# A change to a kernel

A Trainium2 kernel in Tile for eight cores. Each change is traced through the code before it is run; then its result is given, and at the end why.

## The inputs

From the reference program:

~~~python
D_MODEL = 1024
BATCH = 1
SEQ = 256
DEPTH = 2
ATTN_HEADS = 8
ATTN_HEAD_DIM = 64
ATTN_WIDTH = ATTN_HEADS * ATTN_HEAD_DIM
POOL_WINDOWS = (2, 4, 8, 16)
POOL_GROUPS = len(POOL_WINDOWS)
POOL_GROUP_DIM = 64
POOL_WIDTH = POOL_GROUPS * POOL_GROUP_DIM
SSM_GROUPS = 16
SSM_GROUP_DIM = 16
SSM_STATE = 64
SSM_WIDTH = SSM_GROUPS * SSM_GROUP_DIM
MIX_WIDTH = ATTN_WIDTH + POOL_WIDTH + SSM_WIDTH
Q_BLOCK = 128
Q_OFF = 0
K_OFF = Q_OFF + ATTN_WIDTH
V_OFF = K_OFF + ATTN_WIDTH
F_OFF = V_OFF + ATTN_WIDTH
P_OFF = F_OFF + ATTN_HEADS
S_OFF = P_OFF + POOL_WIDTH
N_IN = S_OFF + SSM_WIDTH
FFN_DIM = 2816
N_EXPERTS = 8
TOP_K = 2
EXPERT_DIM = 3584
N_DENSE = (DEPTH + 1) // 2
N_MOE = DEPTH // 2
RMS_EPS = 1e-6
DT_MIN = 1e-3
DT_MAX = 1e-1
NEG_INF = -1e30
kernel_name = "hybrid_fox_pool_s5_moe_trunk"
~~~

The reference program's inputs, by name, type and shape, before any split over the cores:

~~~text
x: bfloat16 [1, 256, 1024]
norm_mix_pre: bfloat16 [2, 1024]
norm_mix_post: bfloat16 [2, 1024]
norm_ffn_pre: bfloat16 [2, 1024]
norm_ffn_post: bfloat16 [2, 1024]
w_in: bfloat16 [2, 1024, 2056]
b_forget: bfloat16 [2, 8]
pool_w: bfloat16 [2, 4, 64, 64]
pool_scale: bfloat16 [2, 256]
ssm_a_re: bfloat16 [2, 16, 64]
ssm_a_im: bfloat16 [2, 16, 64]
ssm_b_re: bfloat16 [2, 16, 64, 16]
ssm_b_im: bfloat16 [2, 16, 64, 16]
ssm_c_re: bfloat16 [2, 16, 16, 64]
ssm_c_im: bfloat16 [2, 16, 16, 64]
ssm_d: bfloat16 [2, 16, 16]
ssm_log_dt: bfloat16 [2, 16]
ssm_w_glu: bfloat16 [2, 256, 256]
ssm_b_glu: bfloat16 [2, 256]
branch_norm_attn: bfloat16 [2, 512]
branch_norm_pool: bfloat16 [2, 256]
branch_norm_ssm: bfloat16 [2, 256]
w_out: bfloat16 [2, 1024, 1024]
ffn_w_gate: bfloat16 [1, 1024, 2816]
ffn_w_up: bfloat16 [1, 1024, 2816]
ffn_w_down: bfloat16 [1, 2816, 1024]
moe_router: bfloat16 [1, 1024, 8]
moe_w_gate: bfloat16 [1, 8, 1024, 3584]
moe_w_up: bfloat16 [1, 8, 1024, 3584]
moe_w_down: bfloat16 [1, 8, 3584, 1024]
~~~

## The kernel

This version passes the check below. Parts that the changes do not touch are left out, as marked.

~~~python
from contextlib import ExitStack
import ml_dtypes
import numpy as np
import concourse.bass as bass
from concourse import mybir
from concourse.kernels.custom_comms.mesh import tile_mesh_alltoall_device
BF = mybir.dt.bfloat16
F16 = mybir.dt.float16
F32 = mybir.dt.float32
ACT = mybir.ActivationFunctionType
ALU = mybir.AluOpType
AX = mybir.AxisListType
GROUPS = [list(range(8))]
EIGHT = ("core_a", "core_b", "hbm")
PAIRS = ("core_a", "core_b")
EPS = 1e-6
MAGIC = 12582912.0
ET = mybir.EngineType
LNEXP = "natural_log_exp_and_others"
SYNC = mybir.DependencyInfo(mybir.DependencyClass.Sync, mybir.DependencyReason.DATA)
def input_shard_spec():
    return {
# ... lines 23 to 40 left out
def _const_bf16():
    p = np.arange(128)
    ident = np.eye(128)
    tri = (p[:, None] <= p[None, :]).astype(np.float64)
    mask = np.where(p[None, :] <= p[:, None], 0.0, -1e30)
    branch = np.where(p < 64, 0, np.where(p < 96, 1, 2))
    width = np.where(p < 64, 512.0, 256.0)
    bones = (branch[:, None] == branch[None, :]) / width[None, :]
    ones = np.ones((128, 128))
    return np.concatenate([ident, tri, ones, mask, bones, ones / 1024.0], axis=1).astype(ml_dtypes.bfloat16)
def _pool_tables():
    t = np.arange(256)
    out = []
    for w in (2, 4, 8, 16):
        cnt = np.minimum(t + 1.0, w)
        a = ((t[None, :] <= t[:, None]) & (t[None, :] > t[:, None] - w)) / cnt[:, None] - np.eye(256)
        at = a.T
        out.append(np.concatenate([at[:128, :], at[128:, 128:]], axis=1))
    return np.concatenate(out, axis=0).astype(np.float16)
def _core_tables():
    out = np.zeros((8, 128, 16), np.float32)
    for r in range(8):
        e = r // 2 * 2
        out[r, :, 0:e] = 1.0
        out[r, :, 8:8 + e + 1] = 1.0
    return out.reshape(8 * 128, 16)
def kernel(tc, ins, outs):
# ... lines 68 to 78 left out
    ):
        def psA():
            return pp.tile([128, 512], F32, tag="pa", bufs=4, name="pa")
        def psD():
            return pp.tile([128, 512], F32, tag="pd", bufs=4, name="pd")
        def four_banks(tag):
            return [pp.tile([128, 512], F32, tag=tag, bufs=4, name="bank") for _ in range(4)]
        def clear(t, eng):
            if eng is nc.vector:
                eng.memset(t[:], 0.0)
            else:
                eng.activation(out=t[:], in_=iota.unsqueeze(1).to_broadcast([128, 2, 256]), func=ACT.Copy, scale=0.0)
        class Carve:
            def __init__(self):
                self.t, self.off = ap.tile([128, 2944], F32, tag="S", name="scr"), 0
            def __call__(self, n, dtype):
                w = n if dtype == F32 else (n + 1) // 2
                w = (w + 7) // 8 * 8
                a = self.t[:, self.off:self.off + w]
                self.off += w
                assert self.off <= 2944, self.off
                return a if dtype == F32 else a.bitcast(dtype)
        in_flight, resume, wgu, wd, big = [], [], [], [], {}
        def bulk(dst, src):
            d = nc.sync.dma_start(out=dst, in_=src)
            if len(in_flight) >= 4:
                tc.add_manual_dep(d.ins, in_flight[-4].ins.name, SYNC, reason="few bulk loads in flight")
            if resume:
                tc.add_manual_dep(d.ins, resume.pop().ins.name, SYNC, reason="behind an exchange")
            in_flight.append(d)
        def win_pieces(w, l):
            src = ins["w_in"][l].rearrange("(k p) n -> p k n", p=128)
            yield w[:, :, 264:296], src[:, :, bass.ds(pid * 32 + 1800, 32)]
            yield w[:, :, 256:257], src[:, :, bass.ds(pid + 1536, 1)]
            for dst, off in ((128, pid * 64 + 1024), (192, (pid // 2) * 64 + 1544), (0, pid * 64), (64, pid * 64 + 512)):
                yield w[:, :, dst:dst + 64], src[:, :, bass.ds(off, 64)]
        def new_win():
            return wp.tile([128, 8, 512], BF, tag="win", name="win")
        def wout_pieces(l):
            w = big["wout"] = wp.tile([128, 8, 1024], BF, tag="wout", name="wout")
            src = ins["w_out"][l]
            for lo, hi, p0, p1 in ((0, 512, 0, 64), (512, 768, 64, 96), (768, 1024, 96, 128)):
                rows = src[lo:hi, :].rearrange("(r p) n -> p r n", p=p1 - p0)
                n = 128 // (p1 - p0)
                for h in range(0, 8, n):
                    yield w[p0:p1, h:h + n, :], rows[:, h:h + n, :]
        def ffn_pieces():
            ffn = wp.tile([128, 8704], BF, tag="ffnw", name="ffn")
# ... lines 127 to 137 left out
        def gu_pieces(c):
            pair = [wp.tile([128, 8, 512], BF, tag=f"{key}{c}", name=f"w{c}") for key in ("moe_w_gate", "moe_w_up")]
            wgu.append(pair)
            for w, key in zip(pair, ("moe_w_gate", "moe_w_up")):
                for e in range(2):
                    lo, hi = max(512 * c, 1792 * e), min(512 * (c + 1), 1792 * (e + 1))
                    if lo >= hi:
                        continue
                    src = ins[key][0, e].rearrange("(k p) n -> p k n", p=128)[:, :, lo - 1792 * e:hi - 1792 * e]
                    step = 2 if hi - lo == 512 else 4
                    for k in range(0, 8, step):
                        yield w[:, k:k + step, lo - 512 * c:hi - 512 * c], src[:, k:k + step, :]
        def wd_pieces():
            src = ins["moe_w_down"][0].rearrange("e (k p) n -> p (e k) n", p=128)
            for n, tag in ((8, "ffnw"), (8, "wout"), (8, "tab"), (4, "win")):
                w = wp.tile([128, n, 1024], BF, tag=tag, name="wd")
                wd.extend((w, k) for k in range(n))
            for h in range(2):
                for k in range(0, 28, 2):
                    w, i = wd[k]
                    yield w[:, i:i + 2, 512 * h:512 * (h + 1)], src[:, k:k + 2, 512 * h:512 * (h + 1)]
# ... lines 159 to 172 left out
        def pump(n, after=None):
            if after is not None:
                resume.append(nc.scalar.copy(out=tick[0:after.shape[0]], in_=after))
            for _ in range(n):
                piece = next(queue, None)
                if piece is not None:
                    bulk(*piece)
        tick = cp.tile([128, 1], F32, name="tick")
        TT = nc.vector.tensor_tensor
        PT = nc.gpsimd.tensor_tensor
        C0 = Carve()
        hall0 = ap.tile([128, 8, 256], F16, tag="h4", bufs=2, name="hall")
        first = ExitStack()
        def open_gather(hall):
            return tc.collective(replica_groups=GROUPS, shared_outs=[hall[:, 0:4, :], hall[:, 4:8, :]], sems=2)
# ... lines 188 to 190 left out
        cb = cp.tile([128, 768], BF, name="cb")
        nc.scalar.dma_start(out=cb[:, 0:128], in_=cb_d[:, 0:128])
        idh = cp.tile([128, 128], F16, name="idh")
        nc.vector.memset(idh[:], 0.0)
        prow = cp.tile([128, 128], BF, name="prow")
# ... lines 196 to 198 left out
        ci = cp.tile([128, 264], F32, name="ci")
# ... lines 200 to 205 left out
        tab = wp.tile([128, 4096], F32, tag="tab", name="tab")
        wglu = tab[:, 0:2048].bitcast(BF).rearrange("p (l r n) -> p l r n", l=2, r=8)
        tab_at = [2048]
        def intab(n, dtype):
            w = n if dtype == F32 else n // 2
            a = tab[:, tab_at[0]:tab_at[0] + w]
            tab_at[0] += (w + 7) // 8 * 8
            assert tab_at[0] <= 4096
            return a if dtype == F32 else a.bitcast(dtype)
        braw = intab(128, BF).rearrange("p (l n h) -> p l n h", l=2, n=2)
        craw = intab(512, BF)[0:32].rearrange("p (l n h) -> p l n h", l=2, n=2)
        nc.vector.memset(braw, 0.0)
        nc.vector.memset(craw, 0.0)
        sp = cp.tile([128, 2, 4], BF, name="sp")
        for g in range(2):
            nc.gpsimd.dma_start(out=sp[64 * g:64 * g + 64, :, 2:3], in_=ins["ssm_log_dt"][:, g:g + 1].partition_broadcast(64))
        for n, key in enumerate(("ssm_a_re", "ssm_a_im")):
            (nc.scalar if n else nc.gpsimd).dma_start(out=sp[:, :, n:n + 1], in_=ins[key].rearrange("l g (p o) -> (g p) l o", o=1))
        for n, sfx in enumerate(("re", "im")):
            for g in range(2):
# ... lines 226 to 234 left out
        core = cp.tile([128, 16], F32, name="core")
# ... lines 236 to 239 left out
        xT = ap.tile([128, 8, 32], F32, name="xT")
        for k in range(8):
            if k % 4 == 0:
                pt = pp.tile([128, 4, 32], BF, tag="pa", bufs=4, name="ptx")
# ... lines 244 to 246 left out
        epst = cp.tile([128, 1], F32, name="epst")
        nc.vector.memset(epst[:], EPS)
        par = cp.tile([128, 128], F32, name="par")
        def load_par(lo, hi):
            ptp = pp.tile([128, 128], BF, tag="pa", bufs=4, name="ptp")
            nc.tensor.transpose(ptp[:, 0:hi - lo], prow[lo:hi, :], identb[lo:hi, lo:hi])
            nc.vector.tensor_copy(out=par[:, lo:hi], in_=ptp[:, 0:hi - lo])
        def gvec(n, l):
            return par[:, n * 16 + l * 8:n * 16 + l * 8 + 8]
        nc.scalar.preload_act_table_set(LNEXP)
        load_par(0, 16)
        def stay_warm(n):
            t = psD()
            for _ in range(n):
                nc.tensor.matmul(t[:], identb, cb[:, 0:512], start=True, stop=True)
        def over_t(v):
            return v.unsqueeze(2).to_broadcast([v.shape[0], 8, 32])
        def over_k(v):
            return v.unsqueeze(1).to_broadcast([v.shape[0], 8, 32])
        HALF = (slice(0, 4), slice(4, 8))
        def half_k(v):
            return v.unsqueeze(1).to_broadcast([v.shape[0], 4, 32])
        def half_t(v):
            return v.unsqueeze(2).to_broadcast([v.shape[0], 4, 32])
        def new_sq():
            return ap.tile([128, 8, 32], BF, tag="sq", bufs=2, name="sq")
        def new_xg():
            return ap.tile([128, 8, 32], F32, tag="xg", bufs=1, name="xg")
        def mean_of(sq, lhsT, ss=None, h=(0, 1)):
            ss = psA() if ss is None else ss
            for k in range(4 * h[0], 4 * h[-1] + 4):
                nc.tensor.matmul(ss[:, 0:32], lhsT, sq[:, k, :], start=(k == 0), stop=(k == 7))
            return ss
        def scale_add(t, r, dst):
            for ks in HALF:
                TT(out=t[:, ks, :], in0=t[:, ks, :], in1=half_k(r[:]), op=ALU.mult)
            for ks in HALF:
                TT(out=dst[:, ks, :], in0=xT[:, ks, :], in1=t[:, ks, :], op=ALU.add)
        def rstd_of(ss):
            r = ap.tile([128, 32], F32, tag="rstd", bufs=2, name="rstd")
            nc.scalar.activation(out=r[:], in_=ss[:, 0:32], func=ACT.Ln, bias=epst[:, 0:1])
            nc.scalar.activation(out=r[:], in_=r[:], func=ACT.Exp, scale=-0.5)
            return r
        def prenorm_gather(n, l, n_pump):
            hall = ap.tile([128, 8, 256], F16, tag="h4", bufs=2, name="hall")
            with open_gather(hall) as cc:
                send_gather(cc, hall, n, l, n_pump)
            return hall[:]
        def send_gather(cc, hall, n, l, n_pump=0, warm=10):
# ... lines 296 to 303 left out
            h = ap.tile([128, 8, 32], F16, tag="hown", bufs=1, name="hown")
# ... lines 305 to 331 left out
        def small(out, in_):
            nc.sync.dma_start(out=out, in_=in_)
            pump(1)
        sd = cp.tile([128, 4], BF, name="sd")
# ... lines 336 to 339 left out
        pw = cp.tile([64, 2, 32], BF, name="pw")
# ... lines 341 to 353 left out
        router = cp.tile([128, 8, 10], BF, name="router")
        rrow = ap.tile([128, 2, 2, 256], BF, tag="sel", name="rrow")[0:8].rearrange("p a b c -> p (a b c)")
        small(out=rrow, in_=ins["moe_router"][0].rearrange("(k p) e -> k (p e)", p=128))
        pump(1)
        spf = cp.tile([128, 2, 4], F32, name="spf")
# ... lines 359 to 361 left out
        sv = cp.tile([128, 2, 16], F32, name="sv")
        def col(i, n=1):
            return sv[:, :, i:i + n]
        def ts(out, in0, a, b, op0, op1, eng=nc.vector):
            eng.tensor_scalar(out=out, in0=in0, scalar1=a, scalar2=b, op0=op0, op1=op1)
        are, aim = spf[:, :, 0:1], spf[:, :, 1:2]
# ... lines 368 to 375 left out
        ph1 = wp.tile([128, 2, 2, 256], F32, tag="moe_w_gate6", name="ph1")
# ... lines 377 to 414 left out
        def scaled_c():
            cr = sv[:, :, 8:9].to_broadcast([128, 2, 32])
            cim = sv[:, :, 9:10].to_broadcast([128, 2, 32])
            for n in range(2):
                PT(out=ctmp[:, :, n, :], in0=cc2[:, :, 1 - n, :], in1=cim, op=ALU.mult)
            for n in range(2):
                PT(out=cc2[:, :, n, :], in0=cc2[:, :, n, :], in1=cr, op=ALU.mult)
            PT(out=cT[:, :, 0, :], in0=cc2[:, :, 0, :], in1=ctmp[:, :, 0, :], op=ALU.subtract)
            PT(out=cc2[:, :, 1, :], in0=cc2[:, :, 1, :], in1=ctmp[:, :, 1, :], op=ALU.add)
            ts(cT[:, :, 2, :], cc2[:, :, 1, :], -1.0, 0.0, ALU.mult, ALU.add, nc.gpsimd)
            ts(cT[:, :, 1, :], cT[:, :, 0, :], -1.0, 0.0, ALU.mult, ALU.add, nc.gpsimd)
        bT = intab(512, BF)[0:32].rearrange("p (l n h) -> p l n h", l=2, n=2)
        cT = intab(192, F16).rearrange("p (l n h) -> p l n h", l=2, n=3)
        dd = cp.tile([32, 2, 32], BF, name="dd")
        sdf = cp.tile([128, 4], F32, name="sdf")
        nc.gpsimd.tensor_copy(out=idh[:], in_=identb)
        def params_rest():
            nc.gpsimd.tensor_copy(out=sdf[0:32, 0:2], in_=sd[0:32, 0:2])
            nc.gpsimd.tensor_copy(out=sdf[64:96, 2:4], in_=sd[64:96, 2:4])
            for l in range(2):
                ts(dd[:, l, :], identb[0:32, 0:32], sdf[0:32, l:l + 1], 0.0, ALU.mult, ALU.add, nc.gpsimd)
        def mixer(l, hT, win, n_pump):
            def tok(k, b):
                return hT[:, k, 128 * b:128 * (b + 1)]
            C = Carve()
            mine = ap.tile([128, 256], F16, tag="mine", name="mine")
            uT = C(256, F16)[0:32]
            p_u, p_tok, p_qk = psA(), psA(), psA()
            for ks in (range(4), range(4, 8)):
                for k in ks:
                    nc.tensor.matmul(p_u[0:32, 0:256], win[:, k, 264:296], hT[:, k, :], start=(k == 0), stop=(k == 7))
                if ks[0]:
                    (nc.scalar.copy if l else nc.vector.tensor_copy)(out=uT, in_=p_u[0:32, 0:256])
                if ks[0] and l == 0:
                    ptb = pp.tile([32, 4, 128], BF, tag="pa", bufs=4, name="ptb")
# ... lines 450 to 453 left out
                for b in range(2):
                    for k in ks:
                        nc.tensor.matmul(
                            p_tok[:, 256 * b:256 * b + 129], tok(k, b), win[:, k, 128:257], start=(k == 0 and b == 0), stop=(k == 7 and b == 1)
                        )
            p_bu = psD()
# ... lines 460 to 464 left out
            if l == 0:
                ptc = pp.tile([128, 4, 32], BF, tag="pd", bufs=4, name="ptc")
# ... lines 467 to 470 left out
            z = ap.tile([128, 2], F32, tag="z", name="z")
            za = ap.tile([128, 2], F32, tag="za", name="za")
# ... lines 473 to 483 left out
            def two(n):
                return cs[:, l, n, :].unsqueeze(1).to_broadcast([128, 2, 256])
# ... lines 486 to 496 left out
            zs = ap.tile([128, 2, 2], F32, tag="zs", name="zs")
            zh = ap.tile([128, 2], F16, tag="zh", name="zh")
# ... lines 499 to 531 left out
            st = ap.tile([128, 6], F32, tag="st", name="st")
            dg = C(256, F16).rearrange("p (b n) -> p b n", b=2)
            spans = ((0, 128), (128, 256))
            def rowmax(b):
                lo, n = spans[b]
                nc.vector.tensor_reduce(out=st[:, b:b + 1], in_=p_s[b][:, 0:n], axis=AX.X, op=ALU.max, negate=True)
            def soft(b):
                lo, n = spans[b]
                nc.scalar.activation(
                    out=pr[:, lo:lo + n], in_=p_s[b][:, 0:n], func=ACT.Exp, bias=st[:, b:b + 1], accum_out=st[:, 2 + b:3 + b]
                )
            def diag(b):
                nc.vector.reciprocal(out=st[:, 4 + b:5 + b], in_=st[:, 2 + b:3 + b])
                ts(dg[:, b, :], identb, st[:, 4 + b:5 + b], 0.0, ALU.mult, ALU.add, nc.gpsimd)
            def scan(n):
                nc.vector.tensor_tensor_scan(
                    out=zz[:, n, :], data0=sv[:, l, 3:4].to_broadcast([128, 256]), data1=t1[:, n, :], initial=0.0, op0=ALU.mult, op1=ALU.add
                )
# ... lines 550 to 580 left out
            mix = ap.tile([128, 8, 32], F16, tag="mix", name="mix")
# ... lines 582 to 592 left out
            mf = ap.tile([128, 8, 32], F32, tag="mf", name="mf")
# ... lines 594 to 597 left out
            for h, ks in enumerate(HALF):
                for ro in range(4 * h, 4 * h + 4):
                    for r in range(8):
                        nc.tensor.matmul(
                            pg[h][:, ro % 4, :], wglu[96:128, l, r, 32 * ro:32 * ro + 32], mix[96:128, r, :], start=False, stop=(r == 7 and ro % 4 == 3)
                        )
                nc.scalar.activation(out=gz[:, ks, :], in_=pg[h], func=ACT.Tanh, scale=0.5)
# ... lines 605 to 614 left out
            mn = ap.tile([128, 8, 32], F16, tag="mn", name="mn")
# ... lines 616 to 622 left out
            for h, ks in enumerate(HALF):
                po = p_x[h][:, 0:128].rearrange("p (m t) -> p m t", m=4)
                for rh in range(2):
                    for m in range(4):
                        for r_ in range(4 * rh, 4 * rh + 4):
                            nc.tensor.matmul(
                                po[:, m, :],
                                wout[:, r_, 128 * (4 * h + m):128 * (4 * h + m + 1)],
                                mn[:, r_, :],
                                start=(m == 0 and r_ == 0),
                                stop=(m == 3 and r_ == 7),
                            )
                nc.scalar.activation(out=sq[:, ks, :], in_=po, func=ACT.Square)
# ... lines 636 to 639 left out
        def new_part():
            part = ap.tile([128, 2, 8, 4, 32], F16, tag="h4", bufs=2, name="part")
            return [part[:, h] for h in range(2)]
        class Halves:
            def __init__(self, rec):
                self.rec = rec.rearrange("p (h r f) -> p h r f", h=2, r=8)
                self.stack, self.inc = ExitStack(), []
                self.cc = self.stack.enter_context(tc.collective(replica_groups=GROUPS, shared_outs=[self.half(0), self.half(1)], sems=2))
            def half(self, h):
                return self.rec[:, h].rearrange("p r f -> p (r f)")
            def send(self, part):
                h = len(self.inc)
                self.inc.append(
                    self.cc.remote_dma_broadcast_einops(
                        self.half(h), part.rearrange("p s m t -> p (s m t)"), remote_sem=self.cc.sems[h], rearrange="R p (S f) -> S p (R f)"
                    )
                )
            def sum_norm_add(self, n, l, warm, dst=None):
                dst = xT[:] if dst is None else dst
                g = gvec(n, l)
                t, sq, ss = new_xg(), new_sq(), psA()
                for h in range(2):
# ... lines 662 to 671 left out
                    mean_of(sq, ones1k, ss, (h,))
                    stay_warm(5 if h else warm)
                scale_add(t, rstd_of(ss), dst)
        params_rest()
        mixer(0, hT, win, 9)
        hT = prenorm_gather(2, 0, 11)
        ptr = pp.tile([128, 8, 8], BF, tag="pa", bufs=4, name="ptr")
# ... lines 679 to 685 left out
        S = Carve()
        hid = S(768, F16).rearrange("p (m t) -> p m t", m=3)
        halves = Halves(S(2048, F16))
        for m, w in enumerate((128, 128, 96)):
# ... lines 690 to 694 left out
            sg = ap.tile([128, 256], F32, tag="sg", bufs=2, name="sg")
            nc.scalar.activation(out=sg[0:w], in_=p_a[0:w, 0:256], func=ACT.Silu)
            nc.vector.tensor_tensor(out=hid[0:w, m, :], in0=sg[0:w], in1=p_b[0:w, 0:256], op=ALU.mult)
        nc.scalar.preload_act_table_set(LNEXP)
        part = new_part()
        for m in range(8):
            p_c = psD()
            for k, w in enumerate((128, 128, 96)):
                nc.tensor.matmul(p_c[:, 0:256], ffd[0:w, k, 128 * m:128 * (m + 1)], hid[0:w, k, :], start=(k == 0), stop=(k == 2))
            src = p_c[:, 0:256].rearrange("p (s t) -> p s t", s=8)
            if m % 2 == 0:
                nc.scalar.activation(out=part[m // 4][:, :, m % 4, :], in_=src, func=ACT.Copy)
            else:
                nc.vector.tensor_copy(out=part[m // 4][:, :, m % 4, :], in_=src)
            if m % 4 == 3:
                halves.send(part[m // 4])
        pump(7, part[1][:, 0, 3, 0:1])
        stay_warm(4)
        halves.sum_norm_add(3, 0, 1)
        hT = prenorm_gather(0, 1, 13)
        mixer(1, hT, big["win1"], 14)
        hT = prenorm_gather(2, 1, 100)
        nc.scalar.preload_act_table_set("silu_and_others")
        gu = four_banks("pa")
        for t in gu:
            clear(t, nc.vector)
        htok = ap.tile([128, 2, 1024], BF, tag="h4", bufs=2, name="htok")
        p_l = psD()
        lg = ap.tile([128, 2, 10], F32, tag="lg", name="lg")
        for h in range(2):
            for b in range(2):
                for k in range(4 * h, 4 * h + 4):
                    nc.tensor.matmul(
                        p_l[:, 10 * b:10 * b + 10], hT[:, k, 128 * b:128 * (b + 1)], router[:, k, :], start=(k == 0 and b == 0), stop=(k == 7 and b == 1)
                    )
            if h:
                nc.vector.tensor_copy(out=lg[:], in_=p_l[:, 0:20].rearrange("p (b e) -> p b e", b=2))
            for b in range(2):
                p_h = pp.tile([128, 4, 128], F16, tag="pd", bufs=4, name="p_h")
                for k in range(4):
                    nc.tensor.transpose(p_h[:, k, :], hT[:, 4 * h + k, 128 * b:128 * (b + 1)], identh)
                nc.scalar.activation(
                    out=htok[:, b, 512 * h:512 * (h + 1)].rearrange("p (k n) -> p k n", k=4), in_=p_h[:], func=ACT.Copy
                )
        stay_warm(2)
        top = ap.tile([128, 2, 8], F32, tag="top", name="top")
        tmp = ap.tile([128, 2, 2, 8], F32, tag="tmp", name="tmp")
        ge = ap.tile([128, 2, 2, 8], F32, tag="ge", name="ge")
        rank = ap.tile([128, 4], F32, tag="rank", name="rank")
        gate = ap.tile([128, 2, 3], F32, tag="gate", name="gate")
        gateh = ap.tile([128, 2, 2], F16, tag="gateh", name="gateh")
        l8 = lg[:, :, 0:8].unsqueeze(2).to_broadcast([128, 2, 2, 8])
        le8 = lg[:, :, 8:10].unsqueeze(3).to_broadcast([128, 2, 2, 8])
        lower = core[:, 0:16].rearrange("p (e j) -> p e j", e=2).unsqueeze(1).to_broadcast([128, 2, 2, 8])
        TT(out=tmp[:], in0=l8, in1=le8, op=ALU.is_equal)
        TT(out=ge[:], in0=l8, in1=le8, op=ALU.is_gt)
        TT(out=tmp[:], in0=tmp[:], in1=lower, op=ALU.mult)
        nc.vector.max(out=top[:, 0, :], in_=lg[:, 0, 0:8])
        TT(out=tmp[:], in0=tmp[:], in1=ge[:], op=ALU.add)
        nc.vector.max(out=top[:, 1, :], in_=lg[:, 1, 0:8])
        nc.vector.tensor_reduce(out=rank[:], in_=tmp[:].rearrange("p b e j -> p (b e) j"), axis=AX.X, op=ALU.add)
        selh = ap.tile([128, 4], F16, tag="selh", name="selh")
        ts(selh[:], rank[:], 1.5, 0.0, ALU.is_lt, ALU.add)
        p_p = psD()
        for b in range(2):
            nc.tensor.matmul(p_p[:, 4:6], onesb, selh[:, 2 * b:2 * b + 2], start=(b == 0), stop=(b == 1))
        nc.tensor.matmul(p_p[:, 0:4], tri256[:, 0:128], selh[:], start=True, stop=False)
        nc.tensor.matmul(p_p[:, 2:4], onesb, selh[:, 0:2], start=False, stop=True)
        stay_warm(2)
        off = ap.tile([128, 4], F32, tag="off", name="off")
        ts(off[:], selh[:], -1000.0, 1000.0, ALU.mult, ALU.add)
        pos = ap.tile([128, 4], F32, tag="pos", name="pos")
        cnt = ap.tile([128, 4], mybir.dt.int32, tag="cnt", name="cnt")
        TT(out=pos[:], in0=p_p[:, 0:4], in1=off[:], op=ALU.add)
        ts(cnt[:, 0:2], p_p[:, 4:6], 1.0, 0.0, ALU.max, ALU.add)
        sel = ap.tile([128, 2, 2, 256], BF, tag="sel", name="sel")
        def select(e, b):
            ts(sel[:, e, b, :], iota1, pos[:, 2 * b + e:2 * b + e + 1], 0.0, ALU.is_equal, ALU.add)
        select(0, 0)
        select(0, 1)
        high = ap.tile([128, 2], F32, tag="high", name="high")
        ts(high[:], cnt[:, 0:2], 128.5, 255.0, ALU.is_gt, ALU.mult)
        ts(cnt[:, 2:4], high[:], 1.0, 0.0, ALU.add, ALU.add)
        regs = [nc.tensor.shape_register(e) for e in range(4)]
        def load_count(e):
            n_sel = nc.values_load(
                cnt[0:1, e:e + 1],
                engines=[ET.PE],
                min_val=1,
                max_val=256,
                skip_runtime_bounds_check_because="a count of at most 256 tokens, raised to at least 1 on the vector engine",
            )
            nc.tensor.move_shape([regs[e]], [[(1, n_sel)]])
        load_count(0)
        def mm_n(e, o, lhsT, rhs, start, stop):
            nc.tensor.matmul(o.shape_from_register(regs[e]), lhsT, rhs.shape_from_register(regs[e]), start=start, stop=stop)
        S = Carve()
        hs = [S(2048, BF).rearrange("p (k c) -> p k c", k=8) for _ in range(2)]
        y = [t.bitcast(F16) for t in hs]
        hid0 = S(1024, BF).rearrange("p (m c) -> p m c", m=4)
        def gather(e, q, banks):
            if True:
                for k in range(2):
                    for b in range(2):
                        mm_n(
                            e,
                            banks[q][:, 256 * k:256 * (k + 1)],
                            htok[:, b, 128 * (2 * q + k):128 * (2 * q + k + 1)],
                            sel[:, e, b, :],
                            b == 0,
                            b == 1,
                        )
                (nc.vector.tensor_copy if q % 2 else nc.scalar.copy)(
                    out=hs[e][:, 2 * q:2 * q + 2, :], in_=banks[q][:].rearrange("p (k c) -> p k c", k=2)
                )
        hid = []
        def gate_up(m):
            e = m // 14
            cw, mo = wgu[m // 4], 128 * (m % 4)
            p_a = gu[m % 4]
            for g in range(2):
                for k in range(8):
                    mm_n(e, p_a[:, 256 * g:256 * (g + 1)], cw[g][:, k, mo:mo + 128], hs[e][:, k, :], k == 0, k == 7)
            sg = ap.tile([128, 256], F32, tag="sg", bufs=2, name="sg")
            nc.scalar.activation(out=sg[:], in_=p_a[:, 0:256], func=ACT.Silu)
            TT(out=hid[m], in0=sg[:], in1=p_a[:, 256:512], op=ALU.mult)
        selT = ap.tile([128, 2, 2, 256], BF, tag="selT", name="selT")
        gcol = ap.tile([128, 4], F32, tag="gcol", name="gcol")
        hid1 = wp.tile([128, 16, 256], BF, tag="moe_w_gate0", name="hid1")
        hid2 = wp.tile([128, 8, 256], BF, tag="moe_w_up0", name="hid2")
        for q in range(4):
            gather(0, q, gu)
        dn = four_banks("pd")
        def spread(m):
            if m in (1, 2):
                select(1, m - 1)
            elif m == 3:
                TT(out=gate[:, :, 2:3], in0=top[:, :, 0:1], in1=top[:, :, 1:2], op=ALU.add)
                ts(gate[:, :, 0:2], lg[:, :, 8:10], 2.0, 0.0, ALU.mult, ALU.add)
                TT(out=gate[:, :, 0:2], in0=gate[:, :, 0:2], in1=gate[:, :, 2:3].to_broadcast([128, 2, 2]), op=ALU.subtract)
                nc.scalar.activation(out=gate[:, :, 0:2], in_=gate[:, :, 0:2], func=ACT.Tanh, scale=0.5)
                ts(gateh[:], gate[:, :, 0:2], 0.5, 0.5, ALU.mult, ALU.add)
            elif m in (4, 5, 6, 7):
                clear(dn[m - 4], nc.vector if m % 2 else nc.scalar)
                if m > 4:
                    load_count(m - 4)
            elif m in (8, 9, 10, 11):
                gather(1, m - 8, dn)
            elif m in (14, 16):
                e = (m - 14) // 2
                pt = dn[2 * e][:, 0:256].bitcast(BF).rearrange("p (j t) -> p j t", j=2)
                for j in range(2):
                    for b in range(2):
                        nc.tensor.transpose(pt[:, j, 128 * b:128 * (b + 1)], sel[:, e, b, 128 * j:128 * (j + 1)], identb)
                nc.vector.tensor_copy(out=selT[:, e], in_=pt)
                for j in range(2):
                    for b in range(2):
                        nc.tensor.matmul(
                            dn[2 * e + 1][:, j:j + 1], sel[:, e, b, 128 * j:128 * (j + 1)], gateh[:, b, e:e + 1], start=(b == 0), stop=(b == 1)
                        )
                nc.vector.tensor_copy(out=gcol[:, 2 * e:2 * e + 2], in_=dn[2 * e + 1][:, 0:2])
        for m in range(28):
            hid.append(hid0[:, m, :] if m < 4 else hid1[:, m - 4, :] if m < 20 else hid2[:, m - 20, :])
            gate_up(m)
            spread(m)
        nc.scalar.preload_act_table_set(LNEXP)
        yT = wp.tile([128, 2, 2, 1024], F16, tag="moe_w_gate1", name="yT")
        part = new_part()
        rec = wp.tile([128, 2048], F16, tag="moe_w_up1", name="rec")
        halves = Halves(rec[:])
        def turn(e, m0):
            for j in range(2):
                pt = pp.tile([128, 256], F16, tag="pa", bufs=4, name="pt")
                for m in range(2):
                    nc.tensor.transpose(pt[:, 128 * m:128 * (m + 1)], y[e][:, m0 + m, 128 * j:128 * (j + 1)], identh)
                o, scale = yT[:, e, j, 128 * m0:128 * m0 + 256], gcol[:, 2 * e + j:2 * e + j + 1]
                if j:
                    nc.scalar.activation(out=o, in_=pt[:], func=ACT.Copy, scale=scale)
                else:
                    ts(o, pt[:], scale, 0.0, ALU.mult, ALU.add)
        def scatter(m0):
            p_c = [psA(), psA()]
            for e in range(2):
                for m in range(2):
                    o = p_c[m][:, 0:256]
                    lo = 128 * (m0 + m)
                    nc.tensor.matmul(o, yT[:, e, 0, lo:lo + 128], selT[:, e, 0, :], start=(e == 0), stop=False)
                    mm_n(2 + e, o, yT[:, e, 1, lo:lo + 128], selT[:, e, 1, :], False, e == 1)
            for m in range(2):
                src = p_c[m][:, 0:256].rearrange("p (s t) -> p s t", s=8)
                (nc.vector.tensor_copy if m else nc.scalar.copy)(out=part[m0 // 4][:, :, m0 % 4 + m, :], in_=src)
            if m0 % 4 == 2:
                halves.send(part[m0 // 4])
        def down(e, m, k0=0, k1=14):
            o = dn[m % 4][:, 256 * e:256 * (e + 1)]
            for k in range(k0, k1):
                w, i = wd[14 * e + k]
                mm_n(e, o, w[:, i, 128 * m:128 * (m + 1)], hid[14 * e + k], k == 0, k == 13)
            if k1 == 14:
                (nc.scalar.copy if m % 2 else nc.vector.tensor_copy)(out=y[e][:, m, :], in_=o)
        for h in range(2):
            for e in range(2):
                late = 12 if h and e else 0
                for k in range(0, late, 2):
                    for m in range(4, 8):
                        down(e, m, k, k + 2)
                    if k == 2:
                        turn(0, 6)
                for m in range(4 * h, 4 * h + 4):
                    down(e, m, late)
                    if m % 4 == 2:
                        turn(e, m - 2)
                    elif m % 4 == 0 and (e or h) and not late:
                        turn(1 - e, m + 2 if e else m - 2)
                    elif m % 4 == 1 and h and not e:
                        scatter(0)
                    elif m % 4 == 3 and h and not e:
                        scatter(2)
                    elif m == 7:
                        scatter(4)
        turn(1, 6)
        scatter(6)
        xo = ap.tile([128, 8, 32], BF, tag="xo", name="xo")
        halves.sum_norm_add(3, 1, 4, xo[:])
        ob = Carve()(1024, BF)[0:32, :].rearrange("p (h f) -> p h f", h=4)
        oall = [wp.tile([32, 8, 256], BF, tag=t, name="oall") for t in ("wout", "win", "moe_w_gate2", "moe_w_up2")]
        with tc.collective(replica_groups=GROUPS, shared_outs=[t[:] for t in oall], sems=4) as cc:
            inc = []
            for q in range(4):
                p_o = pp.tile([128, 256], BF, tag="pa", bufs=4, name="p_o")
                for k in range(2):
                    nc.tensor.transpose(p_o[0:32, 128 * k:128 * (k + 1)], xo[:, 2 * q + k, :], identb)
                (nc.scalar.copy if q % 2 else nc.vector.tensor_copy)(out=ob[:, q, :], in_=p_o[0:32, :])
                inc.append(cc.remote_dma_broadcast_einops(oall[q][:], ob[:, q, :], remote_sem=cc.sems[q], repeat="R p f -> S p R f"))
            for q in range(4):
                cc.wait_inc(cc.sems[q], inc[q], acquire=[oall[q][:]])
                nc.sync.dma_start(out=out[0].rearrange("(r p) f -> p r f", p=32)[:, :, 256 * q:256 * (q + 1)], in_=oall[q][:])
~~~

## The check

Each version is built for the chip and then run in the instruction-level simulator with its race detector on. The run must end, and the outputs must be finite and agree with the reference within bounds. A version can fail by a data race, a semaphore race, a deadlock, NaN or inf, wrong values, a read of memory that it has not written, or a refusal by the build. The simulator fills memory that was never written with NaN and refuses most reads of bytes that still belong to an earlier tile. Tile gives a tile its slot at its first write; tiles of one tag take their slots in the order in which the code first writes them, while other ready work may be reordered; a deadlock over slots is found when the kernel is built. The race detector takes semaphore waits and drains, with what follows from them, as order. Queue order serves between TensorE's matmuls and transposes, except in the row-tile case below; on another engine it does not order a compute instruction's write after an earlier compute instruction's read, whatever the distance. It also counts as data races, when nothing orders them, two engines on one PSUM bank and 32-partition quadrant, reads included; two matmuls from different row tiles of one tiling mode into one bank and quadrant; and two Pool instructions in which different Q7 cores both read or both write the same 16 partitions, the cores being counted from each operand's start partition. A wait on an engine's compute instruction covers its earlier compute instructions. Most reads of SBUF or PSUM bytes last written under another tensor's name are refused, padding included.

## Change 1, to the kernel above

~~~diff
--- before.py
+++ after.py
@@ -894,23 +894,23 @@
                 (nc.scalar.copy if m % 2 else nc.vector.tensor_copy)(out=y[e][:, m, :], in_=o)
         for h in range(2):
             for e in range(2):
-                late = 12 if h and e else 0
+                late = 12 if h else 0
                 for k in range(0, late, 2):
                     for m in range(4, 8):
                         down(e, m, k, k + 2)
-                    if k == 2:
+                    if e and k == 2:
                         turn(0, 6)
+                    elif k == 0 and not e:
+                        turn(1, 2)
+                    elif k in (4, 8) and not e:
+                        scatter(k // 2 - 2)
                 for m in range(4 * h, 4 * h + 4):
                     down(e, m, late)
                     if m % 4 == 2:
                         turn(e, m - 2)
-                    elif m % 4 == 0 and (e or h) and not late:
-                        turn(1 - e, m + 2 if e else m - 2)
-                    elif m % 4 == 1 and h and not e:
-                        scatter(0)
-                    elif m % 4 == 3 and h and not e:
-                        scatter(2)
-                    elif m == 7:
+                    elif m == 0 and e:
+                        turn(0, 2)
+                    elif m == 7 and e:
                         scatter(4)
         turn(1, 6)
         scatter(6)
~~~

### Trace

1. The diff, hunk by hunk, all inside the two loops that drive `down`.
 - `late = 12 if h else 0`: the split k loop now also runs for h=1, e=0. It touches `dn[m%4][:, 0:256]`, `wd` and `hid`.
 - `if e and k == 2: turn(0, 6)`: restricted to e=1.
 - `elif k == 0 and not e: turn(1, 2)`: placed after the first two-k pass. It touches `y[1]`, tag `pa` and `yT`.
 - `elif k in (4, 8) and not e: scatter(k // 2 - 2)`: `pa` banks, `yT`, `selT`, `part`, and one send.
 - The m loop loses the old `turn(1 - e, ...)`, `scatter(0)` and `scatter(2)` arms. It gains `m == 0 and e: turn(0, 2)`, and `scatter(4)` now needs `m == 7 and e`.

2. Full order of calls by hand, to see whether anything is lost or doubled.
 - h=0, e=0 has late=0. `down(0,0..3)` runs with the defaults and `turn(0,0)` follows m=2.
 - h=0, e=1: m=0 gives `down(1,0)` then `turn(0,2)`. m=2 gives `turn(1,0)`.
 - h=1, e=0: at k=0 four `down(0,4..7,0,2)`, then `turn(1,2)`. k=2 has downs only, because `e and k == 2` is false. After k=4 comes `scatter(0)` (4//2-2=0). k=6 adds nothing. After k=8 comes `scatter(2)` (8//2-2=2). k=10 adds nothing. Then m=4..7 run `down(0,m,12)`, with `turn(0,4)` after m=6. `m == 7 and e` is false here.
 - h=1, e=1: `turn(0,6)` after k=2, `turn(1,4)` after m=6, `scatter(4)` after m=7.
 - Tail: `turn(1,6)`, `scatter(6)`.
 Turns are (0,0),(0,2),(0,4),(0,6),(1,0),(1,2),(1,4),(1,6), each once. Scatters are 0,2,4,6, each once and ascending. With h=1, m starts at 4, so the `m == 0` arm cannot fire twice.

3. Does each `turn` read finished `y`? `turn(e,m0)` transposes `y[e][:, m0+m, ...]` for m=0,1.
 - `turn(0,2)` needs y[0] rows 2 and 3, copied in h=0, e=0.
 - `turn(1,2)` needs y[1] rows 2 and 3. `down(1,2)` and `down(1,3)` ran whole in h=0, e=1, and their `if k1 == 14` copies were written before it.
 - `turn(0,4)` follows `down(0,5,12)`; rows 4 and 5 are copied because k1 defaults to 14. m=6 comes after both.
 - `turn(0,6)` sits in e=1, after `down(0,7,12)`.
 - `turn(1,4)` follows `down(1,5,12)`, and `turn(1,6)` comes last.
 Every row has its writer earlier in the code, so Tile tracks a true read-after-write.

4. Does each `scatter` see its `yT`? `scatter(0)` reads columns 0..255 of `yT[:, e, j]`, filled by `turn(0,0)` and `turn(1,0)`, both in h=0. `scatter(2)` reads 256..511, from `turn(0,2)` in h=0 and `turn(1,2)` after k=0; it runs after k=8. `scatter(4)` needs `turn(0,4)` and `turn(1,4)`, both earlier. Registers 2 and 3, used by `mm_n(2 + e, ...)`, were loaded at `spread` m=6 and 7. No operand is read before it is written.

5. Accumulation in the split e=0 pass: are the groups intact? k pairs 0,2,..,10 cover 0..11, and `down(0,m,12)` covers 12 and 13. `k == 0` gives the one start and `k == 13` the one stop. The four open groups go to m=4..7, thus `dn[0]`..`dn[3]`, one group per bank. The Trainium skill states that a first matmul clears the written bits of the whole 2 KiB bank over the quadrants it writes. A second start in the same bank between k=0 and k=13 would therefore break the sum. The other half of each bank, columns 256..511, belongs to e=1. Its h=0 groups ended before, and its h=1 groups start only after `down(0,7,12)`. The interleaved transposes and scatter matmuls write `pa` tiles, which are other banks. No start falls inside an open group.

6. Could the start at h=1, e=0, k=0 spoil e=1 results in the same bank that have not been copied yet? Only bits are cleared, not data, and the e=1 h=0 groups have no matmul left to add. The copy of `dn[3][:, 256:512]` into y[1] row 3 is on another engine. Tile serialises two engines on one bank, so the PE write to `dn[3]` waits for that copy. That wait follows from the tile access, not from removed code.

7. Do the columns past the register count remain finite? `mm_n` writes only the counted columns, while the copy reads all 256. The remainder was cleared in `spread` m=4..7 and afterwards overwritten only by finite data from `gather`, the selT transposes and the gate column. Those precede this loop, and the split order does not change which columns are written.

8. Slots: can `pa` jam? A `turn` writes two `pt` tiles in succession, each released after one copy. A `scatter` holds two `psA` tiles, closed by its own four matmul pairs and two copies. At most two must live together out of four. `gu` has its last read in `gate_up(27)`, well before. `dn` holds all four `pd` slots, and no `psD` is requested until `sum_norm_add` (partly left out), after the last `down`. No cycle appears.

9. Loads: `down(0,4..7,0,2)` needs columns 512.. of k=0,1. `wd_pieces` yields h=1 pieces in ascending k, so interleaved use follows the load order. `turn(1,2)` and both scatters wait on no load of a k beyond those already needed ahead of them in PE order. The bulk DMAs depend on each other and on slot releases, not on these scatters.

10. The send: `scatter(2)` still triggers `halves.send(part[0])`, with all four rows of part[0] written by scatter 0 and 2. `scatter(6)` sends part[1]. `h = len(self.inc)` thus takes 0 then 1, matching `sems[0]` and `sems[1]`. The collective opens in `Halves(rec[:])`, before the loop. The earlier send reads `part[0]`, which is not written again; later scatters write part[1] (m0//4=1). Receive counts are unchanged.

11. Legality: no new operand shape or engine arises. Vector and scalar read `pt` one PSUM input at a time, and the matmul operands are those of existing calls.

12. Weighing: the riskiest new piece is the four interleaved groups in `dn[0..3]`, with PE transposes and scatters between them. It closes through `o = dn[m % 4][:, 256 * e:256 * (e + 1)]`, one open group per bank, and the separate `pa` tag. Nothing found leads to a failure, so a pass is forecast. What remains open is slight: hidden parts of `sum_norm_add` and scheduler timing.

Verdict before the run: it passes the check (chance of passing: 94 in 100).

### Result

The version passed the check.

## Why change 1 passed

A near version read memory that it had not written, or went out of bounds:

~~~text
concourse.bass_interp.WorkerFailure: Worker process crashed during simulation: 1 (exit code 1), 2 (exit code 1), 3 (exit code 1), 4 (exit code 1), 5 (exit code 1), 6 (exit code 1), 7 (exit code 1), 8 (exit code 1)
Worker 1 raised RuntimeError: Attempt to read data for sbuf tensor yT_2144 (id: 157) accessed memory that's potentially conflicting with
- w1_473 (line 139, id: 44)
(The other workers' errors are in this exception's `raised`, and on stderr.)
~~~

From that version to this one:

~~~diff
--- before.py
+++ after.py
@@ -911,5 +911,5 @@
                     elif m == 0 and e:
                         turn(0, 2)
-                    elif m == 7:
+                    elif m == 7 and e:
                         scatter(4)
         turn(1, 6)
~~~

The change could most easily have broken where `scatter` calls meet `yT` columns that no `turn` has filled. In the new order h=1, e=0 runs `turn(1, 2)`, `scatter(0)`, `scatter(2)`, then `turn(0, 4)` after m=6. `turn(1, 4)` comes only in h=1, e=1, after m=6. `scatter(4)` reads `yT[:, e, 0, lo:lo + 128]` and `yT[:, e, 1, ...]` for both e, with `lo` 512 and 640, so it may run only after `turn(1, 4)`. The line `elif m == 7 and e:` keeps it there.

The near version had `elif m == 7:`, which fires also at h=1, e=0. `scatter(4)` then reads columns 512 to 767 of `yT[:, 1]` before any write. `yT` takes tag `moe_w_gate1`, the slot of an earlier weight chunk, so those bytes still belong to that tile; the message names `yT_2144` against `w1_473`. The tile name `w1` fits `name=f"w{c}"` with c=1. The deciding rule is the check's: most reads of bytes that still belong to an earlier tile are refused, and so was this read by a matmul.

In the kernel before the change the plain `elif m == 7:` was safe because, at e=0, `elif m % 4 == 3 and h and not e:` took m=7 first. The change removes that arm.

On a chip. No chip run of this version is shown, and a pass in the simulator leaves that open.

The trace in hindsight. The forecast was right. Step 2 decided it, by listing every call and noting that `m == 7 and e` is false in e=0; step 4 closed it with `scatter(4)` after `turn(0,4)` and `turn(1,4)`. The recount holds: eight turns and four scatters, each once, `part[0]` complete before the first send. Step 12 names the interleaved groups as the riskiest piece, whereas the near version broke on `scatter(4)`'s place. Step 9's "h=1 pieces in ascending k" agrees with `wd_pieces`; its remark on the bulk loads rests partly on left-out queue lines. Step 8's account of the `pd` slots after the loop rests on the partly left-out `sum_norm_add`. The pass settles both doubts for the simulator.

To carry over. When an if/elif chain in a loop loses an arm, list which later arm now catches the freed index values, and check that each call reached that way reads only columns already written.
